# A change to a kernel

A Trainium2 kernel in raw Bass. Each change is traced through the code before it is run; then its result is given, and at the end why.

## The inputs

From the reference program:

~~~python
D_MODEL = 1024
BATCH = 1
SEQ = 1024
DEPTH = 2
GRID_W = 64
CTX_LEN = 256
RET_HEADS = 8
RET_DK = 64
RET_DV = 64
QK_WIDTH = RET_HEADS * RET_DK
RET_WIDTH = RET_HEADS * RET_DV
CONV_CH = 512
CONV_WIDTH = 31
MIX_WIDTH = RET_WIDTH + CONV_CH
D_FF = 4 * D_MODEL
CHUNK = 128
ROPE_BASE = 10000.0
LN_EPS = 1e-5
DEEPNORM_ALPHA = (2 * DEPTH) ** 0.25
DEEPNORM_BETA = (8 * DEPTH) ** -0.25
Q_OFF = 0
K_OFF = Q_OFF + QK_WIDTH
V_OFF = K_OFF + QK_WIDTH
G_OFF = V_OFF + RET_WIDTH
A_OFF = G_OFF + RET_WIDTH
B_OFF = A_OFF + CONV_CH
IN_WIDTH = B_OFF + CONV_CH
kernel_name = 'hybrid_retention_conformer_dit'
_drawn_inputs = setup_inputs
def setup_inputs(seed: int = 0) -> dict:
    key = jax.random.key(seed)
    ks = jax.random.split(key, 22)
    f32 = jnp.float32
    def nrm(k, shape, s):
        return jax.random.normal(k, shape, f32) * s
    base_rate = jnp.log(-jnp.log1p(-(2.0 ** (-5.0 - jnp.arange(RET_HEADS, dtype=f32)))))
    v_scale = jnp.ones((IN_WIDTH,), f32).at[V_OFF:G_OFF].set(DEEPNORM_BETA)
    return {
        'x': nrm(ks[0], (BATCH, SEQ, D_MODEL), 1.0),
        'c': nrm(ks[1], (BATCH, D_MODEL), 1.0),
        'ctx': nrm(ks[2], (BATCH, CTX_LEN, D_MODEL), 1.0),
        'c_ctx': nrm(ks[3], (D_MODEL,), 1.0),
        'w_ada': nrm(ks[4], (DEPTH, D_MODEL, 6 * D_MODEL), 0.5 * D_MODEL ** -0.5),
        'b_ada': nrm(ks[5], (DEPTH, 6 * D_MODEL), 0.01),
        'w_in': nrm(ks[6], (DEPTH, D_MODEL, IN_WIDTH), D_MODEL ** -0.5) * v_scale,
        'ret_log_rate_fwd': base_rate + nrm(ks[7], (DEPTH, RET_HEADS), 0.1),
        'ret_log_rate_bwd': base_rate + nrm(ks[8], (DEPTH, RET_HEADS), 0.1),
        'ret_gn_w': 1.0 + nrm(ks[9], (DEPTH, RET_WIDTH), 0.02),
        'ret_gn_b': nrm(ks[10], (DEPTH, RET_WIDTH), 0.02),
        'conv_w': nrm(ks[11], (DEPTH, CONV_WIDTH, CONV_CH), CONV_WIDTH ** -0.5),
        'conv_b': nrm(ks[12], (DEPTH, CONV_CH), 0.02),
        'conv_ln_w': 1.0 + nrm(ks[13], (DEPTH, CONV_CH), 0.02),
        'conv_ln_b': nrm(ks[14], (DEPTH, CONV_CH), 0.02),
        'w_out': nrm(ks[15], (DEPTH, MIX_WIDTH, D_MODEL), DEEPNORM_BETA * MIX_WIDTH ** -0.5),
        'ln1_w': 1.0 + nrm(ks[16], (DEPTH, D_MODEL), 0.02),
        'ln1_b': nrm(ks[17], (DEPTH, D_MODEL), 0.02),
        'w_ff1': nrm(ks[18], (DEPTH, D_MODEL, D_FF), D_MODEL ** -0.5),
        'w_ff2': nrm(ks[19], (DEPTH, D_FF, D_MODEL), DEEPNORM_BETA * D_FF ** -0.5),
        'ln2_w': 1.0 + nrm(ks[20], (DEPTH, D_MODEL), 0.02),
        'ln2_b': nrm(ks[21], (DEPTH, D_MODEL), 0.02),
    }
def setup_inputs(seed=0):
    import zlib
    import numpy as np
    out = dict(_drawn_inputs(seed))
    spreads = {}
    factors = {'b_ada': 6.312,
     'ret_log_rate_fwd': 22.648,
     'ret_log_rate_bwd': 22.712,
     'ret_gn_w': 41.925,
     'ret_gn_b': 41.938,
     'conv_b': 8.0,
     'conv_ln_w': 34.129,
     'conv_ln_b': 34.402}
    for name, (base, spread) in spreads.items():
        noise = np.random.default_rng([zlib.crc32(name.encode()), seed]).standard_normal(out[name].shape)
        drawn = base * np.exp(spread * noise) if base else spread * noise
        out[name] = jnp.asarray(drawn.astype(out[name].dtype))
    for name, factor in factors.items():
        out[name] = (out[name] * factor).astype(out[name].dtype)
    return out
~~~

## The kernel

This version passes the check below. Parts that the changes do not touch are left out, as marked.

~~~python
from contextlib import ExitStack
import numpy as np
import concourse.bass as bass
from concourse import mybir
from concourse.alu_op_type import AluOpType as ALU
F32 = mybir.dt.float32
F32R = mybir.dt.float32r
ACT = mybir.ActivationFunctionType
AX = mybir.AxisListType
P = 128
D = 1024
KT = D // P
DEPTH = 2
CTX_TILES, LAT_TILES = 2, 8
NT = CTX_TILES + LAT_TILES
NTOK = NT * P
HEADS, DK = 8, 64
PAIRS = HEADS // 2
CONV = 512
TAPS = 31
REACH = TAPS // 2
# ... lines 22 to 28 left out
BLK = 256
# ... lines 30 to 40 left out
UNIT_OF = {group: sum(2 if kind == "AB" else 4 for kind, _ in GROUPS[:i]) for i, group in enumerate(GROUPS)}
PROJ_BANKS = 3
# ... lines 43 to 46 left out
def conv_chain(layer):
    lat = len(chunks_of(layer)) - 2
    return [(tap, r) for r in (*range(lat, lat + 2), *range(lat)) for tap in range(TAPS)]
def mix_in_plan(layer):
    tiles = tiles_of(layer)
    runs = len(chunks_of(layer))
    steps = []
    for kind, i in GROUPS:
        if kind == "AB":
            steps += [(half, i, r) for r in range(runs) for half in "BA"]
        else:
            steps += [(kind, i, t) for t in range(NT)]
    def last_step(u):
        group = max((g for g in GROUPS if UNIT_OF[g] <= u), key=UNIT_OF.get)
        kind = group[0] if group[0] == "Q" else "BA"[u - UNIT_OF[group]]
        return max(n for n, st in enumerate(steps) if st[:2] == (kind, group[1]))
    loads = [(u, 0 if u < RING else last_step(u - RING)) for u in range(4, IN_UNITS + 4)]
# ... lines 64 to 74 stand in the diff
                if loads and loads[0][1] <= n:
                    plan.append(("load", loads.pop(0)[0]))
        if consumed and pieces:
            plan.append(("ada_load", *pieces[0]))
            consumed = False
# ... lines 80 to 120 stand in the diff
            ct, a = taps.pop(0)
            b = a
            while b < len(chain) and room > 0:
                room -= P * chunks_of(layer)[chain[b][1]][1] // 2
                b += 1
            plan.append(("taps", ct, a, b))
# ... lines 127 to 148 left out
    dist = i[None, :] - i[:, None]
    cols = np.stack([-(i + 1), -(P - i), -(P - 1 - i), -i], axis=1)
# ... lines 151 to 161 left out
def layer_counts(l):
    n = len(tiles_of(l))
    runs = len(chunks_of(l))
# ... lines 165 to 167 left out
    each = {
        1: "kdec_done mask_arg mask_exp zero_set",
        2: "dec_op one_added",
        n: "scaled cvt_done cnorm cn_var cn_pow conv_aff gn_cent gn_var gn_pow gn_norm mix_a mix_b mixtr_done "
           "cn_shift mix_hi mix_lo silu_g sq_done ln_var ln_pow ln_shift ln_act ln1_done ln2_var ln2_pow ln2_shift "
           "ln2_act ln2_done",
        n // 2: "ln_x ln_own ln2_x ln2_own",
# ... lines 175 to 189 stand in the diff
    for name in "y_done y_gated y_read".split():
# ... lines 191 to 196 stand in the diff
    es = ExitStack()
    with es:
# ... lines 199 to 206 left out
        cv_d = nc.dram_tensor("conv_columns", (DEPTH, 4, P, NTOK), F32, kind="Internal").ap()
        x_d = nc.dram_tensor("residual_rows", (LAT_TILES * P, D), F32, kind="Internal").ap()
# ... lines 209 to 218 left out
        KEEP, Y_SIZE = 656, 6400
        WORK = KEEP + NT * D + Y_SIZE
        work = sb("work", [P, WORK])
        def carver(at, limit):
            state = [at]
            def take(*shape):
# ... lines 225 to 228 left out
                if len(shape) == 2:
                    piece = piece.rearrange("p (a b) -> p a b", b=shape[1])
                elif len(shape) == 3:
                    piece = piece.rearrange("p (a b c) -> p a b c", b=shape[1], c=shape[2])
                return piece
            return take
        keep = carver(0, KEEP)
        ident = keep(P)
        expo = keep(4)
        neg_half = keep(16)
        decay = keep(2, HEADS)
# ... lines 240 to 246 stand in the diff
        bn = keep(2, 12)
        mv = keep(2, 2)
        rs = keep(2, 1)
        shift = keep(2, 1)
        cond = keep(KT, 2)
        cond_s = keep(KT, 2)
        gstat = keep(2, 3 * HEADS)
        XA = KEEP
# ... lines 255 to 281 stand in the diff
        gate_row = y(2, 512)
        g_in = y(2, 512)
# ... lines 284 to 293 left out
        H_AT = X_WORDS + 2 * W_WORDS
        ada_half = [plain[:, at + SLOTS:at + H_WORDS] for at in (H_AT, H_AT + H_WORDS)]
# ... lines 296 to 303 stand in the diff
        const_in, half_set = sem("const_in"), sem("half_set")
        cond_in, cond_ready = sem("cond_in"), sem("cond_ready")
# ... lines 306 to 311 left out
        counts, pairs = layer_counts(0)
        S = {name: sem(name) for name in counts}
# ... lines 314 to 321 left out
        BEFORE = [counted_before(l) for l in range(DEPTH)]
        PLANS = [mix_in_plan(l) for l in range(DEPTH)]
# ... lines 324 to 416 left out
        def project(pe, l, u0, t, out_ps, first_tile, last_tile, done, part=slice(0, 512)):
# ... lines 418 to 474 left out
        def ln_source_ready(eng, l, which, t_last):
# ... lines 476 to 479 left out
            else:
                eng.wait_ge(x_in[[CTX_TILES - 1, CTX_TILES + 3, NT - 1].index(t_last)], 16)
        def conv_ranges(l):
            lat = 2 * REACH + CTX_TILES * P
            runs = [(CTX_TILES * P, 512, lat), (CTX_TILES * P + 512, 512, lat + 512)]
            return ([(0, CTX_TILES * P, 0)] if l < DEPTH - 1 else []) + runs
        def has_query(l, t):
            return t in tiles_of(l)
        def queries_before(l, q):
            return sum(has_query(l, i % NT) for i in range(q))
# ... lines 490 to 495 stand in the diff
            sp.dma_start(ident, const_cols[:, 0:P]).then_inc(const_in, 16)
# ... lines 497 to 532 left out
            for l in range(DEPTH):
# ... lines 534 to 550 left out
                steps, plan = PLANS[l]
                q = 0
                R = len(conv_ranges(l))
                for a in plan:
                    if a[0] == "evac" and steps[a[1]][0] == "Q":
                        _, p, t = steps[a[1]]
                        if has_query(l, t):
                            sp.wait_ge(S["evac_q"], s0["evac_q"] + queries_before(l, q) + 1)
# ... lines 559 to 574 stand in the diff
                        ada_stored(a[1])
                        ada_bias_load(a[1])
                if l == 0:
                    ada_stored(ADA_OWN[-1] + 1)
# ... lines 579 to 585 stand in the diff
                    if j >= 2:
                        sp.wait_ge(S["z_read"], s0["z_read"] + j - 1)
                    if l:
                        src = x_d[(t - CTX_TILES) * P:(t - CTX_TILES + 1) * P, :]
                    elif t < CTX_TILES:
                        src = ctx[0, t * P:(t + 1) * P, :]
                    else:
                        src = x[0, (t - CTX_TILES) * P:(t - CTX_TILES + 1) * P, :]
                    sp.dma_start(X[:, t, :], src).then_inc(S["res_in"][j % 2], 16)
# ... lines 595 to 651 left out
        def _(pe):
# ... lines 653 to 673 left out
            for l in range(DEPTH):
# ... lines 675 to 709 left out
                for a in plan:
                    if a[0] == "proj":
# ... lines 712 to 715 left out
                        if steps[j][0] == "Q" and has_query(l, steps[j][2]):
                            pe.wait_ge(S["evac_q"], s0["evac_q"] + queries_before(l, qn[j + 1]))
                        elif steps[j][0] == "Q":
                            pe.wait_ge(S["v_ready"], s0["v_ready"] + qn[j + 1])
                        elif steps[j][0] == "B":
                            pe.wait_ge(S["sig_done"], s0["sig_done"] + bs[j + 1])
                        else:
                            pe.wait_ge(S["glu_done"], s0["glu_done"] + as_[j + 1])
# ... lines 724 to 755 stand in the diff
                        if k == 0:
# ... lines 757 to 759 left out
                ps_c, ps_z, ps_m = banks[4:6], banks[2:4], banks[0:2]
                for st in range(n + 3):
                    if st < n:
# ... lines 763 to 765 left out
                        elif st == 0:
                            pe.wait_ge(S["evac_q"], s0["evac_q"] + n * PAIRS)
# ... lines 768 to 774 stand in the diff
                        mm.then_inc(S["cvt_done"], 1)
# ... lines 776 to 868 left out
        def _(act):
# ... lines 870 to 891 left out
            for l in range(DEPTH):
# ... lines 893 to 913 left out
                for a in plan:
                    if a[0] == "load":
                        load(l, a[1])
                    elif a[0] == "ada_load":
                        _, s, k = a
                        act.wait_ge(ada_used, KT * s + k)
                        ada_piece_load(s, k)
                    elif a[0] == "masks":
                        act.wait_ge(S["small_in"], s0["small_in"] + (96 if l else 32))
                        nc.scalar.activation(decay, decay, ACT.Exp).then_inc(S["dec_op"], 1)
                        act.wait_ge(S["dec_op"], s0["dec_op"] + 1)
                        act.wait_ge(const_in, 32)
                        nc.scalar.activation(q_dec[:, :, 0], decay[:, 0, :], ACT.Exp, scale=expo[:, 0:1])
# ... lines 927 to 935 stand in the diff
                    elif a[0] == "evac":
                        i = a[1]
                        kind, p, t = steps[i]
                        ps = ps_proj[i % PROJ_BANKS]
                        if kind == "A":
                            continue
                        act.wait_ge(S["proj_done"], s0["proj_done"] + i + 1)
                        if kind == "B":
# ... lines 944 to 946 left out
                            nc.scalar.activation(sig[:, 0:w], ps[:, 0:w], ACT.Sigmoid).then_inc(S["sig_done"], 1)
                        else:
# ... lines 949 to 961 stand in the diff
                                    act.wait_ge(S["g_st"][q % 2], s0["g_st"] + 16 * (stored // 2))
                                nc.scalar.activation(g_out[:, q % 2, :], ps[:, 3 * P:4 * P], ACT.Copy).then_inc(S["evac_q"], 1)
                    elif a[0] == "post":
                        i = a[1]
                        kind, p, t = steps[i]
# ... lines 967 to 998 stand in the diff
                        act.wait_ge(S["g_in"][st % 2], s0["g_in"] + 16 * (st // 2 + 1))
# ... lines 1000 to 1005 left out
                        nc.scalar.activation(X[:, T[st], 512:D], banks[4 + st % 2][:, :], ACT.Identity,
                                             bias=shift[:, st % 2, :], scale=rs[:, st % 2, :]).then_inc(S["cnorm"], 1)
# ... lines 1008 to 1080 left out
        def _(pool):
# ... lines 1082 to 1085 left out
            for l in range(DEPTH):
                s0, T = BEFORE[l], tiles_of(l)
                n = len(T)
                for u in range(2 if l else 0, 4):
                    split_low(pool, l, u)
# ... lines 1091 to 1097 stand in the diff
                    if a[0] == "load":
                        split_low(pool, l, a[1])
                    elif a[0] == "evac" and steps[a[1]][0] == "Q":
                        _, p, t = steps[a[1]]
                        if q == 0:
                            pool.wait_ge(S["rope_in"], s0["rope_in"] + 32)
                            pool.wait_ge(S["kdec_done"], s0["kdec_done"] + 1)
                        pool.wait_ge(S["qk_ready"], s0["qk_ready"] + q + 1)
                        if q >= 2:
                            pool.wait_ge(S["u_done"], s0["u_done"] + q - 1)
                        src = qk_raw[:, q % 2, :].rearrange("p (h f e) -> p h f e", h=4, e=2)
                        dst = qk_rot[:, q % 2, :].rearrange("p (h f e) -> p h f e", h=4, e=2)
                        tmp = rot_tmp.rearrange("p (h f e) -> p h f e", h=4, e=2)
                        if not has_query(l, t):
                            src, dst, tmp = (piece[:, 2:] for piece in (src, dst, tmp))
                        half = [P, 4 if has_query(l, t) else 2, DK // 2]
                        cos = rope[:, t, 0, :].unsqueeze(1).to_broadcast(half)
                        sin = rope[:, t, 1, :].unsqueeze(1).to_broadcast(half)
                        if q:
                            pool.wait_ge(S["rot_done"], s0["rot_done"] + 2 * q)
                        for e in range(2):
                            nc.gpsimd.tensor_tensor(dst[:, :, :, e], src[:, :, :, e], cos, ALU.mult).then_inc(S["rot_part"], 1)
                            nc.gpsimd.tensor_tensor(tmp[:, :, :, e], src[:, :, :, 1 - e], sin, ALU.mult).then_inc(S["rot_part"], 1)
# ... lines 1121 to 1134 stand in the diff
                        pool.wait_ge(S["cn_var"], s0["cn_var"] + st + 1)
                        nc.gpsimd.tensor_tensor(rs[:, st % 2, :], mv[:, st % 2, 1:2], neg_half[:, 0:1], ALU.pow).then_inc(S["cn_pow"], 1)
                        pool.wait_ge(S["gn_var"], s0["gn_var"] + st + 1)
                        nc.gpsimd.tensor_tensor(gstat[:, st % 2, 2 * HEADS:], gstat[:, st % 2, HEADS:2 * HEADS], neg_half[:, 0:HEADS], ALU.pow).then_inc(S["gn_pow"], 1)
                        o = X[:, T[st], 0:512]
                        if st == 0:
                            pool.wait_ge(S["rows_in"], s0["rows_in"] + 96)
# ... lines 1142 to 1186 left out
        def _(dve):
# ... lines 1188 to 1225 left out
            for l in range(DEPTH):
                s0, T = BEFORE[l], tiles_of(l)
                n = len(T)
                for s in range(0 if l else ADA_FIRST):
# ... lines 1230 to 1232 left out
                    last = nc.vector.tensor_scalar(columns, turned, float(s), None, ALU.add)
# ... lines 1234 to 1240 left out
                mid = REACH + CTX_TILES * P
                nc.vector.memset(u_t[:, :, mid:mid + 2 * REACH], 0.0)
                link(nc.vector.memset(u_t[:, :, UT - REACH:UT], 0.0))
                steps, plan = PLANS[l]
# ... lines 1245 to 1252 stand in the diff
                        _, ct, r = steps[i]
                        t0, nt = chunks_of(l)[r]
                        dve.wait_ge(S["proj_done"], s0["proj_done"] + i + 1)
                        dve.wait_ge(S["sig_done"], s0["sig_done"] + as_[i] + 1)
                        if ct >= 2:
                            dve.wait_ge(S["conv_op"], s0["conv_op"] + (ct - 1) * TAPS * R)
                        at = REACH + t0 * P + (2 * REACH if t0 >= CTX_TILES else 0)
                        nc.vector.tensor_tensor(u_t[:, ct % 2, at:at + nt * P], ps_proj[i % PROJ_BANKS][:, 0:nt * P], sig[:, 0:nt * P], ALU.mult).then_inc(S["glu_done"], 1)
                    elif a[0] == "ada_row":
                        ada_bias(a[1])
                    elif a[0] == "masks":
# ... lines 1264 to 1267 left out
                        for h in range(HEADS):
                            link(nc.vector.tensor_scalar(masks[:, h, :], dist[:, 1, :], decay[:, 1, h:h + 1], None, ALU.mult))
                            last = nc.vector.scalar_tensor_tensor(masks[:, h, :], dist[:, 0, :], decay[:, 0, h:h + 1], masks[:, h, :], ALU.mult, ALU.add)
                            if h < HEADS - 1:
                                link(last)
                        last.then_inc(S["mask_arg"], 1)
                        dve.wait_ge(S["mask_exp"], s0["mask_exp"] + 1)
                        link(nc.vector.scalar_tensor_tensor(masks, masks, K_SCALE, ident_s.unsqueeze(1).to_broadcast([P, HEADS, P]), ALU.mult, ALU.add))
                    elif a[0] == "scan":
                        p = a[1]
                        base = 2 * NT * p
# ... lines 1279 to 1315 stand in the diff
                        if (ct, a0) == (0, 0):
                            dve.wait_ge(S["conv_in"], s0["conv_in"] + 80)
                        if a0 == 0:
# ... lines 1319 to 1326 stand in the diff
                            acc_ps = ps_conv[:, 0:w]
                            if tap == 0:
                                if ct or i:
                                    dve.wait_ge(S["conv_op"], before)
# ... lines 1331 to 1337 stand in the diff
                        t, par = T[st], st % 2
                        ps = banks[4 + par]
                        o = X[:, t, 0:512].rearrange("p (h e) -> p h e", h=HEADS)
                        xc = X[:, t, 512:D]
                        mean, var, rstd = (gstat[:, par, i * HEADS:(i + 1) * HEADS] for i in range(3))
# ... lines 1343 to 1480 left out
~~~

## The check

Each version is built for the chip and then run in the instruction-level simulator with its race detector on. The run must end, and the outputs must be finite and agree with the reference within bounds. A version can fail by a data race, a semaphore race, a deadlock, NaN or inf, wrong values, a read of memory that it has not written, or a refusal by the build. The simulator fills memory that was never written with NaN and refuses most reads of bytes that still belong to an earlier tile.

## Change 1, to the kernel above

~~~diff
--- before.py
+++ after.py
@@ -64,11 +64,11 @@
     chain = conv_chain(layer)
     group_end = {last_step(UNIT_OF[g] + (1 if g[0] == "AB" else 3)) for g in GROUPS}
     plan, evacs, posts, ready = [], list(range(len(steps))), [i for i, st in enumerate(steps) if st[0] == "Q"], []
-    scored, valued, scanned, evac_at, taps = set(), set(), set(), {}, []
+    valued, evac_at, taps, to_score, to_attend = set(), {}, [], [], []
     n = 0
     pieces = [(s, k) for s in (() if layer else ADA_OWN) for k in range(KT)]
     finished, stored, pause, consumed = [], [], 2, False
-    while n < len(steps) or posts or len(valued) < PAIRS * len(tiles) or pieces or finished or stored:
+    while n < len(steps) or posts or to_score or to_attend or len(valued) < PAIRS * len(tiles) or pieces or finished or stored:
         if n < len(steps):
             plan.append(("proj", n))
             for k in range(2 if n in group_end else 1):
@@ -80,41 +80,39 @@
         if finished:
             plan.append(("ada_row", finished[0]))
             stored.append((finished.pop(0), n))
-        now = ready[:1] if ready and ready[0] in scored else []
-        if n < len(steps):
-            for p, t in now:
-                plan.append(("values", p, t))
-                valued.add(ready.pop(0))
-            if ready:
-                plan.append(("scores", *ready[0]))
-                scored.add(ready[0])
-        else:
-            following = [x for x in ready if x not in scored][:1]
-            for x in following:
-                plan.append(("scores", *x))
-                scored.add(x)
-            for p, t in now:
-                plan.append(("values", p, t))
-                valued.add(ready.pop(0))
+        scores_now, to_score = to_score, []
+        attend_now, to_attend = to_attend, []
+        tail = n > len(steps) + 1
+        for p, t in ready[:1]:
+            plan.append(("values", p, t, tail, scores_now[0] if scores_now and not tail else None))
+            valued.add(ready.pop(0))
         while evacs and evacs[0] <= n:
             kind, p, t = steps[evacs[0]]
-            if kind == "Q" and p and t in tiles and (p - 1, t) not in valued:
-                break
             if kind == "A":
                 assert all(ct > p - 2 for ct, _ in taps)
                 if t == runs - 1:
                     taps.append((p, 0))
             plan.append(("evac", evacs[0]))
             evac_at[evacs.pop(0)] = n
-        k = 0
-        while posts and k < 2 and evac_at.get(posts[0], n) < n:
+        post_now = None
+        if posts and evac_at.get(posts[0], n) < n:
             kind, p, t = steps[posts[0]]
-            plan.append(("post", posts.pop(0)))
-            k += 1
+            if not p or t not in tiles or (p - 1, t) in valued:
+                post_now = posts.pop(0)
+        for p, t in attend_now:
+            plan.append(("attend", p, t, post_now))
+        if post_now is not None:
+            kind, p, t = steps[post_now]
+            plan.append(("post", post_now, attend_now[0] if attend_now else None))
+            if t in tiles:
+                to_score.append((p, t))
             if t == NT - 1:
                 plan.append(("scan", p))
                 assert not p or all((p - 1, u) in valued for u in tiles)
                 ready += [(p, u) for u in tiles]
+        for p, t in scores_now:
+            plan.append(("scores", p, t))
+            to_attend.append((p, t))
         width = 4 * P if n >= len(steps) or steps[n][0] == "Q" else chunks_of(layer)[steps[n][2]][1] * P
         room = 3 * width
         while taps and room > 0:
@@ -175,15 +173,15 @@
     }
     counts = {name: k for k, names in each.items() for name in names.split()}
     counts.update(
-        small_in=96 if l else 32, mod2_in=64, conv_in=80, rope_in=32, rows_in=96, gate_in=64, gate2_in=32, ln2_in=32, cv_st=64,
+        small_in=96 if l else 32, mod2_in=64, conv_in=80, rope_in=32, rows_in=96, gate_in=64, gate2_in=32, ln2_in=32,
         tr_in=t_in + t_mlp, hi_in=t_in + t_mlp, mod_in=t_in + t_mlp, split_in=t_in + t_mlp, gn_aff=2 * n,
         proj_done=2 * conv_steps + q_tiles, post_evac=ret_steps,
         sig_done=conv_steps, glu_done=conv_steps, conv_op=4 * TAPS * runs, scan_op=2 * NT * PAIRS,
         rot_part=4 * q_tiles, rot_done=2 * q_tiles,
         z_done=2 * n, z_read=2 * n)
-    for name in "qk_ready v_ready vdec_done u_done u_evac".split():
+    for name in "qk_ready v_ready ksc_done u_done u_evac".split():
         counts[name] = q_tiles
-    for name in "evac_q qd_done sd_done score_done prob_done val_done comb_a comb_b comb_done".split():
+    for name in "evac_q qsc_done sd_done score_done prob_done att_done att_evac val_done comb_done".split():
         counts[name] = ret_steps
     for name in "h_done relu_done h_sq h_high h_split".split():
         counts[name] = hidden
@@ -191,6 +189,7 @@
         counts[name] = shares
     pairs = {"g_st": 8 * ret_steps, "o_st": 8 * ret_steps}
     pairs.update({name: 8 * n for name in "o_in g_in cv_in res_in".split()})
+    pairs["cv_st"] = 32 * runs
     return counts, pairs
 def build(nc, x, c, ctx, c_ctx, w_ada, b_ada, w_in, rate_f, rate_b, gn_w, gn_b, conv_w, conv_b,
           cln_w, cln_b, w_out, ln1_w, ln1_b, w_ff1, w_ff2, ln2_w, ln2_b, const_cols, const_rope, out):
@@ -240,7 +239,7 @@
         q_dec = keep(HEADS, 2)
         k_dec = keep(HEADS, 2)
         k_dec_raw = keep(HEADS, 2)
-        c_dec = keep(2, PAIRS)
+        c_dec = keep(HEADS)
         cw = keep(4, TAPS)
         cb = keep(4)
         modc = keep(4, 2, KT)
@@ -255,27 +254,27 @@
         YA = XA + NT * D
         X = work[:, XA:YA].rearrange("p (t d) -> p t d", d=D)
         m = carver(XA, WORK)
-        v_sb = m(NT, P)
-        qk_t = m(NT, 2, P)
-        kv_u = m(NT, 2, DK)
-        state = m(NT, 2, DK)
+        qd_t = m(NT, 2 * P)
+        o_intra = m(NT, P)
+        kv_u = m(NT, P)
+        state = m(NT, P)
         u_t = m(2, UT)
-        acc = m(NTOK)
+        acc = m(2, 4 * P)
         rope = m(NT, 2, DK // 2)
         masks = m(HEADS, P)
+        v_sb = m(4, P)
+        k_t = m(2, P)
         qk_raw = m(2, 2 * P)
         qk_rot = m(2, 2 * P)
         rot_tmp = m(2 * P)
-        v_dec = m(2 * P)
+        k_sc = m(2 * P)
         g_out = m(2, P)
         probs = m(2, 2 * P)
-        diag_both = m(8 * P)
-        q_diag = diag_both[:, 0:4 * P].rearrange("p (a b) -> p a b", a=2)
-        s_diag = diag_both[:, 4 * P:].rearrange("p (a b) -> p a b", a=2)
-        inter = m(2 * P)
+        q_diag = m(2, 2 * P)
+        s_both = m(2, P)
         o_out = m(2, P)
         sig = m(512)
-        dist = inter.rearrange("p (a b) -> p a b", b=P)
+        dist = o_intra[:, 0:2, :]
         ident_s = o_out[:, 0, :]
         y = carver(YA, WORK)
         rows = y(4, 512)
@@ -296,8 +295,9 @@
         ada_b = [work[:, WORK - 2 * P:WORK], plain[:, ADA_PIECES_FIRST * D:ADA_PIECES_FIRST * D + 2 * P]]
         banks = [es.enter_context(nc.psum_tensor(f"bank{i}", [P, 512], F32)) for i in range(8)]
         ps_proj = banks[0:PROJ_BANKS]
-        ps_tr, ps_u = banks[4][:, 0:2 * P], banks[4][:, 2 * P:]
-        ps_sc, ps_o = banks[5][:, 0:2 * P], banks[6]
+        ps_tr = banks[4]
+        ps_sc = banks[5][:, 0:2 * P]
+        ps_u, ps_att = banks[6][:, 0:P], banks[6][:, P:2 * P]
         ps_conv, ps_ada = banks[3], banks[7]
         raw_in = [sem(f"raw_in{i}") for i in range(2)]
         w_high, w_ready, w_used = sem("w_high"), sem("w_ready"), sem("w_used")
@@ -490,6 +490,11 @@
         def row_of(l, p, t):
             T = tiles_of(l)
             return p * len(T) + T.index(t)
+        F_ORDER = list(range(NT))
+        B_ORDER = [1, 0] + list(range(NT - 1, CTX_TILES - 1, -1))
+        HALVES = [(slice(0, DK), F_ORDER), (slice(DK, P), B_ORDER)]
+        def ps_value(l, r, tail):
+            return banks[r % 3][:, 0:P] if tail else banks[5][:, 2 * P:3 * P]
         block = es.enter_context(nc.Block())
         @block.sync
         def _(sp):
@@ -559,16 +564,18 @@
                             sp.dma_start(g_d[l, t * P:(t + 1) * P, p * P:(p + 1) * P], g_out[:, q % 2, :]).then_inc(S["g_st"][q % 2], 16)
                         q += 1
                     if a[0] == "values":
-                        _, p, t = a
+                        _, p, t, _, _ = a
                         r = row_of(l, p, t)
                         sp.wait_ge(S["comb_done"], s0["comb_done"] + r + 1)
                         sp.dma_start(o_d[l, t * P:(t + 1) * P, p * P:(p + 1) * P], o_out[:, r % 2, :]).then_inc(S["o_st"][r % 2], 16)
                     if a[0] == "taps":
                         _, ct, a0, a1 = a
-                        if a1 == TAPS * R:
-                            sp.wait_ge(S["conv_op"], s0["conv_op"] + (ct + 1) * TAPS * R)
-                            c0 = conv_ranges(l)[0][0]
-                            sp.dma_start(cv_d[l, ct, :, c0:], acc[:, c0:]).then_inc(S["cv_st"], 16)
+                        for k in range(R):
+                            if a0 < TAPS * (k + 1) <= a1:
+                                g = ct * R + k
+                                at, w, _ = conv_ranges(l)[conv_chain(l)[TAPS * k][1]]
+                                sp.wait_ge(S["conv_op"], s0["conv_op"] + (g + 1) * TAPS)
+                                sp.dma_start(cv_d[l, ct, :, at:at + w], acc[:, g % 2, 0:w]).then_inc(S["cv_st"][g % 2], 16)
                     if a[0] == "ada_row":
                         ada_store(a[1])
                     if a[0] == "ada_bias" and a[1] in ADA_OWN:
@@ -579,7 +586,7 @@
                 for par in range(2):
                     sp.wait_ge(S["g_st"][par], s0["g_st"] + 16 * (n * PAIRS // 2))
                     sp.wait_ge(S["o_st"][par], s0["o_st"] + 16 * (n * PAIRS // 2))
-                sp.wait_ge(S["cv_st"], s0["cv_st"] + 64)
+                    sp.wait_ge(S["cv_st"][par], s0["cv_st"] + 32 * R)
                 def residual(j):
                     t = T[j]
                     sp.wait_ge(S["mixtr_done"], s0["mixtr_done"] + j + 1)
@@ -724,32 +731,62 @@
                         project_step(i)
                     elif a[0] == "post":
                         q = qn[a[1]]
+                        _, p, t = steps[a[1]]
                         pe.wait_ge(S["rot_done"], s0["rot_done"] + 2 * (q + 1))
-                        pe.wait_ge(S["vdec_done"], s0["vdec_done"] + q + 1)
+                        pe.wait_ge(S["ksc_done"], s0["ksc_done"] + q + 1)
+                        pe.wait_ge(S["v_ready"], s0["v_ready"] + q + 1)
                         if q:
                             pe.wait_ge(S["u_evac"], s0["u_evac"] + q)
                         src = qk_rot[:, q % 2, :]
-                        if has_query(l, steps[a[1]][2]):
-                            for h in range(2):
-                                nc.tensor.transpose(ps_tr[:, h * P:(h + 1) * P], src[:, h * P:(h + 1) * P], ident)
-                        nc.tensor.matmul(ps_u[:, 0:2 * P], src[:, P:2 * P], v_dec, start=True, stop=True).then_inc(S["u_done"], 1)
+                        if has_query(l, t):
+                            pe.wait_ge(S["qsc_done"], s0["qsc_done"] + row_of(l, p, t) + 1)
+                            for i, piece in enumerate((src, qk_raw[:, q % 2, :])):
+                                for h in range(2):
+                                    nc.tensor.transpose(ps_tr[:, (2 * i + h) * P:(2 * i + h + 1) * P], piece[:, h * P:(h + 1) * P], ident)
+                        attended = sum(1 for b in plan[:plan.index(a)] if b[0] == "attend" and b[3] != a[1])
+                        if attended:
+                            pe.wait_ge(S["att_evac"], s0["att_evac"] + attended)
+                        for h in range(2):
+                            mm = nc.tensor.matmul(ps_u[:, h * DK:(h + 1) * DK], k_sc[:, h * P:(h + 1) * P], v_sb[:, q % 4, h * DK:(h + 1) * DK], start=True, stop=True)
+                        mm.then_inc(S["u_done"], 1)
                     elif a[0] == "scores":
                         _, p, t = a
                         r = row_of(l, p, t)
-                        pe.wait_ge(S["qd_done"], s0["qd_done"] + r + 1)
+                        pe.wait_ge(S["post_evac"], s0["post_evac"] + r + 1)
                         if r:
                             pe.wait_ge(S["prob_done"], s0["prob_done"] + r)
-                        nc.tensor.matmul(ps_sc[:, 0:2 * P], qk_t[:, t, 1, :], q_diag[:, r % 2, :], start=True, stop=True).then_inc(S["score_done"], 1)
+                        earlier = [b for b in plan[:plan.index(a)] if b[0] == "values" and b[4] != (p, t) and not b[3]]
+                        if earlier:
+                            pe.wait_ge(S["comb_done"], s0["comb_done"] + len(earlier))
+                        nc.tensor.matmul(ps_sc[:, 0:2 * P], k_t[:, r % 2, :], q_diag[:, r % 2, :], start=True, stop=True).then_inc(S["score_done"], 1)
+                    elif a[0] == "attend":
+                        _, p, t, _ = a
+                        r, q = row_of(l, p, t), p * NT + t
+                        pe.wait_ge(S["prob_done"], s0["prob_done"] + r + 1)
+                        if r:
+                            pe.wait_ge(S["att_evac"], s0["att_evac"] + r)
+                        posted = sum(1 for b in plan[:plan.index(a)] if b[0] == "post")
+                        if posted:
+                            pe.wait_ge(S["u_evac"], s0["u_evac"] + posted)
+                        for h in range(2):
+                            mm = nc.tensor.matmul(ps_att[:, h * DK:(h + 1) * DK], probs[:, r % 2, h * P:(h + 1) * P], v_sb[:, q % 4, h * DK:(h + 1) * DK], start=True, stop=True)
+                        mm.then_inc(S["att_done"], 1)
                     elif a[0] == "values":
-                        _, p, t = a
+                        _, p, t, tail, _ = a
                         r = row_of(l, p, t)
-                        pe.wait_ge(S["prob_done"], s0["prob_done"] + r + 1)
                         pe.wait_ge(S["sd_done"], s0["sd_done"] + r + 1)
-                        if r:
-                            pe.wait_ge(S["comb_b"], s0["comb_b"] + r)
+                        if tail:
+                            pe.wait_ge(S["evac_q"], s0["evac_q"] + n * PAIRS)
+                            pe.wait_ge(S["comb_done"], s0["comb_done"] + r - 2)
+                        else:
+                            if r:
+                                pe.wait_ge(S["comb_done"], s0["comb_done"] + r)
+                            scored = sum(1 for b in plan[:plan.index(a)] if b[0] == "scores")
+                            if scored:
+                                pe.wait_ge(S["prob_done"], s0["prob_done"] + scored)
                         for h in range(2):
-                            nc.tensor.matmul(ps_o[:, h * DK:(h + 1) * DK], probs[:, r % 2, h * P:(h + 1) * P], v_sb[:, t, h * DK:(h + 1) * DK], start=True, stop=True)
-                        nc.tensor.matmul(ps_o[:, P:3 * P], qk_t[:, t, 0, :], s_diag[:, r % 2, :], start=True, stop=True).then_inc(S["val_done"], 1)
+                            mm = nc.tensor.matmul(ps_value(l, r, tail)[:, h * DK:(h + 1) * DK], qd_t[:, t, h * P:(h + 1) * P], s_both[:, r % 2, h * DK:(h + 1) * DK], start=True, stop=True)
+                        mm.then_inc(S["val_done"], 1)
                     elif a[0] == "ada":
                         _, s, k = a
                         pe.wait_ge(piece_in, 32 * (KT * (s - ADA_FIRST) + k + 1))
@@ -768,7 +805,8 @@
                             pe.wait_ge(S["post_evac"], s0["post_evac"] + n * PAIRS)
                             pe.wait_ge(S["u_evac"], s0["u_evac"] + NT * PAIRS)
                             pe.wait_ge(S["prob_done"], s0["prob_done"] + n * PAIRS)
-                            pe.wait_ge(S["comb_b"], s0["comb_b"] + n * PAIRS)
+                            pe.wait_ge(S["comb_done"], s0["comb_done"] + n * PAIRS)
+                            pe.wait_ge(S["att_evac"], s0["att_evac"] + n * PAIRS)
                             pe.wait_ge(S["conv_op"], s0["conv_op"] + 4 * TAPS * len(chunks))
                         for ct in range(4):
                             mm = nc.tensor.transpose(ps_c[st % 2][:, ct * P:(ct + 1) * P], cv_in[:, st % 2, ct, :], ident)
@@ -927,9 +965,8 @@
                         nc.scalar.activation(q_dec[:, :, 1], decay[:, 1, :], ACT.Exp, scale=expo[:, 1:2])
                         nc.scalar.activation(k_dec_raw[:, :, 0], decay[:, 0, :], ACT.Exp, scale=expo[:, 2:3])
                         nc.scalar.activation(k_dec_raw[:, :, 1], decay[:, 1, :], ACT.Exp, scale=expo[:, 3:4])
-                        for h in range(2):
-                            rows64 = slice(h * DK, (h + 1) * DK)
-                            last = nc.scalar.activation(c_dec[rows64, :, :], decay[rows64, :, h::2], ACT.Exp, scale=-float(P))
+                        for d, (half, _) in enumerate(HALVES):
+                            last = nc.scalar.activation(c_dec[half, :], decay[half, d, :], ACT.Exp, scale=-float(P))
                         last.then_inc(S["dec_op"], 1)
                         act.wait_ge(S["mask_arg"], s0["mask_arg"] + 1)
                         nc.scalar.activation(masks, masks, ACT.Exp).then_inc(S["mask_exp"], 1)
@@ -949,13 +986,13 @@
                             q = qn[i]
                             if q >= 2:
                                 act.wait_ge(S["rot_done"], s0["rot_done"] + 2 * (q - 1))
+                                act.wait_ge(S["u_done"], s0["u_done"] + q - 1)
                             own = slice(0 if has_query(l, t) else P, 2 * P)
                             nc.scalar.activation(qk_raw[:, q % 2, own], ps[:, own], ACT.Copy).then_inc(S["qk_ready"], 1)
-                            if p:
-                                act.wait_ge(S["vdec_done"], s0["vdec_done"] + q - NT + 1)
-                                if t in T:
-                                    act.wait_ge(S["val_done"], s0["val_done"] + row_of(l, p - 1, t) + 1)
-                            nc.scalar.activation(v_sb[:, t, :], ps[:, 2 * P:3 * P], ACT.Copy).then_inc(S["v_ready"], 1)
+                            if q >= 4:
+                                act.wait_ge(S["u_done"], s0["u_done"] + q - 3)
+                                act.wait_ge(S["att_done"], s0["att_done"] + queries_before(l, q - 3))
+                            nc.scalar.activation(v_sb[:, q % 4, :], ps[:, 2 * P:3 * P], ACT.Copy).then_inc(S["v_ready"], 1)
                             if has_query(l, t):
                                 stored = queries_before(l, q)
                                 if stored >= 2:
@@ -967,32 +1004,38 @@
                         q = qn[i]
                         act.wait_ge(S["u_done"], s0["u_done"] + q + 1)
                         if has_query(l, t):
-                            nc.scalar.activation(qk_t[:, t, :, :], ps_tr.rearrange("p (a b) -> p a b", b=P), ACT.Copy).then_inc(S["post_evac"], 1)
+                            r = row_of(l, p, t)
+                            if r >= 2:
+                                act.wait_ge(S["score_done"], s0["score_done"] + r - 1)
+                            if p:
+                                act.wait_ge(S["val_done"], s0["val_done"] + row_of(l, p - 1, t) + 1)
+                            nc.scalar.activation(k_t[:, r % 2, :], ps_tr[:, P:2 * P], ACT.Copy)
+                            for h in range(2):
+                                r64 = slice(h * DK, (h + 1) * DK)
+                                nc.scalar.activation(q_diag[r64, r % 2, h * P:(h + 1) * P], ps_tr[r64, 0:P], ACT.Copy)
+                            nc.scalar.activation(qd_t[:, t, :], ps_tr[:, 2 * P:], ACT.Copy).then_inc(S["post_evac"], 1)
                         if p:
                             act.wait_ge(S["scan_op"], s0["scan_op"] + 2 * NT * p)
-                        for h in range(2):
-                            r64 = slice(h * DK, (h + 1) * DK)
-                            last = nc.scalar.activation(kv_u[r64, t, :, :], ps_u[r64, h * P:(h + 1) * P].rearrange("p (a b) -> p a b", b=DK), ACT.Copy)
+                        for half, order in HALVES:
+                            last = nc.scalar.activation(kv_u[half, order.index(t), :], ps_u[half, :], ACT.Copy)
                         last.then_inc(S["u_evac"], 1)
-                    elif a[0] == "scores":
-                        _, p, t = a
+                    elif a[0] == "attend":
+                        _, p, t, beside = a
                         r = row_of(l, p, t)
-                        if r >= 2:
-                            act.wait_ge(S["score_done"], s0["score_done"] + r - 1)
-                        act.wait_ge(S["post_evac"], s0["post_evac"] + r + 1)
-                        for h in range(2):
-                            r64 = slice(h * DK, (h + 1) * DK)
-                            last = nc.scalar.activation(q_diag[r64, r % 2, h * P:(h + 1) * P], qk_t[r64, t, 0, :], ACT.Copy)
-                        last.then_inc(S["qd_done"], 1)
+                        act.wait_ge(S["att_done"], s0["att_done"] + r + 1)
+                        if beside is not None:
+                            act.wait_ge(S["u_done"], s0["u_done"] + qn[beside] + 1)
+                        if p:
+                            act.wait_ge(S["comb_done"], s0["comb_done"] + row_of(l, p - 1, t) + 1)
+                        nc.scalar.activation(o_intra[:, t, :], ps_att, ACT.Copy).then_inc(S["att_evac"], 1)
                     elif a[0] == "values":
-                        _, p, t = a
+                        _, p, t, _, _ = a
                         r = row_of(l, p, t)
                         act.wait_ge(S["scan_op"], s0["scan_op"] + 2 * NT * (p + 1))
                         if r >= 2:
                             act.wait_ge(S["val_done"], s0["val_done"] + r - 1)
-                        for h in range(2):
-                            r64 = slice(h * DK, (h + 1) * DK)
-                            last = nc.scalar.activation(s_diag[r64, r % 2, h * P:(h + 1) * P].rearrange("p (a b) -> p a b", b=DK), state[r64, t, :, :], ACT.Copy)
+                        for half, order in HALVES:
+                            last = nc.scalar.activation(s_both[half, r % 2, :], state[half, order.index(t), :], ACT.Copy)
                         last.then_inc(S["sd_done"], 1)
                 for st in range(n + 2):
                     if st < n:
@@ -1091,7 +1134,7 @@
                 pool.wait_ge(S["split_in"], s0["split_in"] + N_IN0)
                 if l:
                     pool.wait_ge(x_st, 32)
-                nc.gpsimd.memset(diag_both, 0.0).then_inc(S["zero_set"], 1)
+                nc.gpsimd.memset(q_diag, 0.0).then_inc(S["zero_set"], 1)
                 steps, plan = PLANS[l]
                 q = 0
                 for a in plan:
@@ -1121,14 +1164,18 @@
                         pool.wait_ge(S["rot_part"], s0["rot_part"] + 4 * (q + 1))
                         nc.gpsimd.tensor_tensor(dst[:, :, :, 0], dst[:, :, :, 0], tmp[:, :, :, 0], ALU.subtract).then_inc(S["rot_done"], 1)
                         nc.gpsimd.tensor_tensor(dst[:, :, :, 1], dst[:, :, :, 1], tmp[:, :, :, 1], ALU.add).then_inc(S["rot_done"], 1)
-                        pool.wait_ge(S["v_ready"], s0["v_ready"] + q + 1)
+                        pool.wait_ge(S["rot_done"], s0["rot_done"] + 2 * (q + 1))
                         if q:
                             pool.wait_ge(S["u_done"], s0["u_done"] + q)
                         kd = k_dec_raw if (l == DEPTH - 1 and t < CTX_TILES) else k_dec
                         by_head = [P, 2, 2, DK]
-                        nc.gpsimd.tensor_tensor(v_dec.rearrange("p (h d e) -> p h d e", h=2, d=2),
-                                                v_sb[:, t, :].rearrange("p (h e) -> p h e", h=2).unsqueeze(2).to_broadcast(by_head),
-                                                kd[:, 2 * p:2 * p + 2, :].unsqueeze(3).to_broadcast(by_head), ALU.mult).then_inc(S["vdec_done"], 1)
+                        scaled = [(k_sc, P, kd, "ksc_done")]
+                        if has_query(l, t):
+                            scaled.append((qk_raw[:, q % 2, :], 0, q_dec, "qsc_done"))
+                        for to, at, dec, done in scaled:
+                            nc.gpsimd.tensor_tensor(to.rearrange("p (h d e) -> p h d e", h=2, d=2),
+                                                    qk_rot[:, q % 2, at:at + P].rearrange("p (h e) -> p h e", h=2).unsqueeze(2).to_broadcast(by_head),
+                                                    dec[:, 2 * p:2 * p + 2, :].unsqueeze(3).to_broadcast(by_head), ALU.mult).then_inc(S[done], 1)
                         q += 1
                 for st in range(n + 1):
                     if st < n:
@@ -1245,8 +1292,6 @@
                 qn, bs, as_ = ([sum(st[0] == kind for st in steps[:i]) for i in range(len(steps) + 1)] for kind in "QBA")
                 runs = conv_ranges(l)
                 R = len(runs)
-                F_ORDER = list(range(NT))
-                B_ORDER = [1, 0] + list(range(NT - 1, CTX_TILES - 1, -1))
                 for a in plan:
                     if a[0] == "evac" and steps[a[1]][0] == "A":
                         i = a[1]
@@ -1279,37 +1324,31 @@
                         dve.wait_ge(S["u_evac"], s0["u_evac"] + NT * (p + 1))
                         if p:
                             dve.wait_ge(S["sd_done"], s0["sd_done"] + n * p)
-                        nc.vector.memset(state[:, F_ORDER[0], 0, :], 0.0).then_inc(S["scan_op"], 1)
-                        nc.vector.memset(state[:, B_ORDER[0], 1, :], 0.0).then_inc(S["scan_op"], 1)
+                        for h in range(2):
+                            nc.vector.memset(state[:, 0, h * DK:(h + 1) * DK], 0.0).then_inc(S["scan_op"], 1)
                         for k in range(1, NT):
-                            for d, order in enumerate((F_ORDER, B_ORDER)):
-                                dve.wait_ge(S["scan_op"], s0["scan_op"] + base + 2 * k + d - 1)
-                                nc.vector.scalar_tensor_tensor(state[:, order[k], d, :], state[:, order[k - 1], d, :], c_dec[:, d, p:p + 1],
-                                                               kv_u[:, order[k - 1], d, :], ALU.mult, ALU.add).then_inc(S["scan_op"], 1)
+                            for h in range(2):
+                                dve.wait_ge(S["scan_op"], s0["scan_op"] + base + 2 * k + h - 1)
+                                cols = slice(h * DK, (h + 1) * DK)
+                                nc.vector.scalar_tensor_tensor(state[:, k, cols], state[:, k - 1, cols], c_dec[:, 2 * p + h:2 * p + h + 1],
+                                                               kv_u[:, k - 1, cols], ALU.mult, ALU.add).then_inc(S["scan_op"], 1)
                     elif a[0] == "scores":
                         _, p, t = a
                         r = row_of(l, p, t)
                         dve.wait_ge(S["score_done"], s0["score_done"] + r + 1)
                         if r >= 2:
-                            dve.wait_ge(S["val_done"], s0["val_done"] + r - 1)
+                            dve.wait_ge(S["att_done"], s0["att_done"] + r - 1)
                         nc.vector.tensor_tensor(probs[:, r % 2, :], ps_sc[:, 0:2 * P], masks[:, 2 * p:2 * p + 2, :].rearrange("p a b -> p (a b)"), ALU.mult).then_inc(S["prob_done"], 1)
                     elif a[0] == "values":
-                        _, p, t = a
+                        _, p, t, tail, beside = a
                         r = row_of(l, p, t)
                         dve.wait_ge(S["val_done"], s0["val_done"] + r + 1)
-                        if r:
-                            dve.wait_ge(S["comb_done"], s0["comb_done"] + r)
-                        by_dir = inter.rearrange("p (h d e) -> p h d e", h=2, d=2)
-                        nc.vector.tensor_tensor(inter.rearrange("p (a e) -> p a e", e=DK), ps_o[:, P:3 * P].rearrange("p (a e) -> p a e", e=DK),
-                                                q_dec[:, 2 * p:2 * p + 2, :].rearrange("p a b -> p (a b)").unsqueeze(2).to_broadcast([P, 4, DK]), ALU.mult).then_inc(S["comb_a"], 1)
-                        dve.wait_ge(S["comb_a"], s0["comb_a"] + r + 1)
-                        nc.vector.tensor_tensor(by_dir[:, :, 0, :], ps_o[:, 0:P].rearrange("p (h e) -> p h e", h=2),
-                                                by_dir[:, :, 0, :], ALU.add).then_inc(S["comb_b"], 1)
-                        dve.wait_ge(S["comb_b"], s0["comb_b"] + r + 1)
+                        if beside:
+                            dve.wait_ge(S["score_done"], s0["score_done"] + row_of(l, *beside) + 1)
+                        dve.wait_ge(S["att_evac"], s0["att_evac"] + r + 1)
                         if r >= 2:
                             dve.wait_ge(S["o_st"][r % 2], s0["o_st"] + 16 * (r // 2))
-                        nc.vector.tensor_tensor(o_out[:, r % 2, :].rearrange("p (h e) -> p h e", h=2), by_dir[:, :, 0, :],
-                                                by_dir[:, :, 1, :], ALU.add).then_inc(S["comb_done"], 1)
+                        nc.vector.tensor_tensor(o_out[:, r % 2, :], ps_value(l, r, tail), o_intra[:, t, :], ALU.add).then_inc(S["comb_done"], 1)
                     elif a[0] == "taps":
                         _, ct, a0, a1 = a
                         chain = conv_chain(l)
@@ -1319,8 +1358,9 @@
                             dve.wait_ge(S["glu_done"], s0["glu_done"] + (ct + 1) * R)
                         for i in range(a0, a1):
                             (tap, r), before = chain[i], s0["conv_op"] + ct * TAPS * R + i
-                            if i == TAPS - 1 and ct:
-                                dve.wait_ge(S["cv_st"], s0["cv_st"] + 16 * ct)
+                            g = ct * R + i // TAPS
+                            if tap == TAPS - 1 and g >= 2:
+                                dve.wait_ge(S["cv_st"][g % 2], s0["cv_st"] + 16 * (g // 2))
                             at, w, src = runs[r]
                             taps_in = u_t[:, ct % 2, src + tap:src + tap + w]
                             wcol = cw[:, ct, tap:tap + 1]
@@ -1331,7 +1371,7 @@
                                 nc.vector.tensor_scalar(acc_ps, taps_in, wcol, cb[:, ct:ct + 1], ALU.mult, ALU.add).then_inc(S["conv_op"], 1)
                             else:
                                 dve.wait_ge(S["conv_op"], before)
-                                into = acc[:, at:at + w] if tap == TAPS - 1 else acc_ps
+                                into = acc[:, g % 2, 0:w] if tap == TAPS - 1 else acc_ps
                                 nc.vector.scalar_tensor_tensor(into, taps_in, wcol, acc_ps, ALU.mult, ALU.add).then_inc(S["conv_op"], 1)
                 for st in range(n + 3):
                     if st < n:
~~~

### Trace

1. Hunks in order.
 - Plan: `scored`/`scanned` go; `to_score` and `to_attend` come in; one post per trip; `values` carries `tail` and a beside-score.
 - Counts: `ksc_done`, `qsc_done`, `att_done`, `att_evac` replace `vdec_done`, `qd_done`, `comb_a`, `comb_b`; `cv_st` becomes a pair.
 - Buffers: `qd_t`, `o_intra`, `k_t`, `k_sc`, `s_both` are new; `v_sb` becomes a ring of 4; `acc` becomes two 512-word slots; `dist` aliases `o_intra`.
 - PSUM: `ps_tr` takes bank 4; `ps_sc` and values share bank 5; `ps_u` and `ps_att` share bank 6; tail values use banks 0-2.
 - SP: stores per conv run. PE: post, scores, attend, values. ACT: `c_dec`, evac, post, attend, values. Pool: `k_sc` and scaled q. DVE: scan, probs, one combine, taps.

2. Space in `m`, limit 17296-656 = 16640 words. With UT = 15+256+30+1024+15 = 1340, the new sum is 2560+1280+1280+1280+2680+1024+640+1024+512+256+512+512+256+256+256+512+512+256+256+512 = 16376 words, or 65504 of 66560 bytes. The old sum is also 16376. The end, 656+16376 = 17032, stays below `ada_b` at 17040. It fits.

3. Mathematics. `k_sc` holds k times `kd` as (h, d, e), so `ps_u` for head h has rows (d, e) and 64 value columns. `kv_u[half, order.index(t), :]` places the forward half at rows 0-63 and the backward half at 64-127. `c_dec[half]` is `exp(-P*decay[half, d])`, one column per head, and the scan reads column 2p+h. `qd_t` is the transpose of q times `q_dec` in the same (d, e) rows, so the K=128 product adds both directions. `probs` as lhsT [key, query] times v gives the intra part. The sum equals the old three-part combine.

4. Does the plan put any wait before its producer? Take contiguous Q steps: evac q in trip q, post q in q+1, scores in q+2, attend in q+3. ACT evac q waits `u_done` q-1, which is post q-2 in trip q-1. For q>=4 it waits post q-4 (trip q-3) and attend q-4 (trip q-1). All are earlier. Example q=10 with all tiles queried: slot 2, `u_done` 9 and `att_done` queries_before(7)=7, hence attends 0-6. Pair p's post t wants (p-1,t) valued; values for p-1 begin one trip after its last post, N+2, and post (p,0) also falls in N+2 after the values entry. With eight query tiles in layer 1 they come sooner relative to their posts. No lag accumulates.

5. Bank 6. Could ACT read one half while PE writes the other? Attend on PE waits `att_evac` r and `u_evac` of every post planned before it. Post waits `u_evac` q and every attend except the one beside it. For that one, ACT `attend` waits `u_done` of the beside post before reading, so PE has finished both writes. The next PE write waits for both reads. PE's post needs nothing that ACT issues after that attend, so the pairing cannot lock. Each `start=True` clears bits rather than data, as the Trainium skill's PSUM page states, and no group here accumulates across matmuls.

6. Bank 5. Values wait `comb_done` r and `prob_done` for all planned scores. Scores wait `prob_done` r and `comb_done` for earlier values, leaving out the one naming it. DVE then waits `score_done` for that beside tile before reading values. PE's scores need `post_evac` from the previous trip, while DVE is held only at this trip's values. The intermediate PE attend uses `prob_done` from the previous trip's scores. No cycle closes.

7. Tail. `n > len(steps)+1`: with Q last, the last post is in trip len, its score in len+1, and tail values begin at len+2. No score is left to pair. Bank r%3 waits `evac_q` = n*PAIRS and `comb_done` r-2, so r-3 has been read. r=37 uses bank 1 and needs 35 combines, rows 0-34. If an AB group came last, `evac_q` would not cover DVE's GLU reads; `GROUPS` is among the lines left out, but the threshold itself fits Q last. Later banks 0-2 follow the `comb_done` n*PAIRS wait in PE order.

8. Rings. `qk_raw` is rewritten by Pool after `rot_done` 2(q+1), transposed after `qsc_done`, and overwritten by ACT after `u_done` q-1. `k_sc` waits `u_done` q. `k_t` and `q_diag` wait `score_done` r-1, hence score r-2. `qd_t` waits `val_done` for (p-1,t). `o_intra` waits `comb_done` for (p-1,t), planned at least two trips earlier. `probs` waits attend r-2. `s_both` waits value r-2. `state` waits `sd_done` n*p and `kv_u` waits `scan_op` 2*NT*p. `q_dec` is newly read by Pool; `kdec_done` is awaited at q=0, and its producer is not printed.

9. Conv stores. Layer 0 has R=3, chain order 1,2,0, g from 0 to 11: six stores per parity, 96 = 32*3. Layer 1 has g 0-7: four per parity, 64 = 32*2. DVE at g=2 waits `cv_st[0]` 16 only when writing `acc`; at g=11 it waits `cv_st[1]` 80, five earlier stores. SP derives the range from `conv_chain(l)[TAPS * k][1]`, so offset and slot agree. The separate parity semaphores keep two stores from filling one count.

10. Moved aliases. Old `dist` sat at offset 15352, beyond X (10240 words). New `dist` sits at 2560, inside X tile 2, and `rope` moves from 10360 to 10104, overlapping the last 136 words of X tile 9. Could a constant load land while X still holds the layer's input, or while it is being stored? The loads are among the left-out SP lines. Pool's memset in the same area waits `split_in` N_IN0 and, for l, `x_st` 32, so that region is already gated on the input pass; whether SP waits likewise is not printed. Nothing printed shows a failure. Within the phase, `o_intra` is first written after `att_done`, which follows `prob_done`, itself issued by DVE after the masks that read `dist`.

11. Zeroing. `q_diag` alone needs zeros now; `s_both` is fully written by both halves. PE's first post waits `rot_done` from Pool work queued behind the memset, and ACT's diagonal write follows `u_done`. The wait on `zero_set` itself is unprinted.

12. Weighing. No printed wait is short and no cycle was found. The riskiest new access is the paired attend and post in bank 6, closed by `act.wait_ge(S["u_done"], s0["u_done"] + qn[beside] + 1)`. The residual risk is the moved `dist` and `rope` bytes, which would show as a data race if their load is not gated on X. The forecast is a pass.

Verdict before the run: it passes the check (chance of passing: 69 in 100).

### Result

The version passed the check. It also gave the right result on a Trainium2 chip.

## Why change 1 passed

A near version failed with a data race:

~~~text
PsumBankConflict: PSUM bank conflict (core 0): Activation READ(bank5) and the earlier DVE READ(bank5) both use PSUM bank 5, partitions 0-31, and nothing orders them: the earlier instruction is DVE instruction #135 and engine Activation is only synchronized with DVE instructions through #117.
Prior Instruction I-15491 : DVE TensorTensor wait:S[score_done]>=1 out=[dt.float32@work_set+14984:[[17296, 128], [1, 256]]] in=[dt.float32@bank5_set:[[512, 128], [1, 256]], dt.float32@work_set+11400:[[17296, 128], [1, 256]]] op=AluOpType.mult  update:S[prob_done]++1
[cut]
~~~

From that version to this one (the hunks that bear on the fault; 3 others are left out):

~~~diff
--- before.py
+++ after.py
@@ -295,6 +297,6 @@
         ps_proj = banks[0:PROJ_BANKS]
         ps_tr = banks[4]
-        ps_sc, ps_u = banks[5][:, 0:2 * P], banks[5][:, 2 * P:3 * P]
-        ps_att = banks[6][:, P:2 * P]
+        ps_sc = banks[5][:, 0:2 * P]
+        ps_u, ps_att = banks[6][:, 0:P], banks[6][:, P:2 * P]
         ps_conv, ps_ada = banks[3], banks[7]
         raw_in = [sem(f"raw_in{i}") for i in range(2)]
@@ -493,5 +495,5 @@
         HALVES = [(slice(0, DK), F_ORDER), (slice(DK, P), B_ORDER)]
         def ps_value(l, r, tail):
-            return (banks[r % 3] if tail else banks[6])[:, 0:P]
+            return banks[r % 3][:, 0:P] if tail else banks[5][:, 2 * P:3 * P]
         block = es.enter_context(nc.Block())
         @block.sync
@@ -742,7 +744,7 @@
                                 for h in range(2):
                                     nc.tensor.transpose(ps_tr[:, (2 * i + h) * P:(2 * i + h + 1) * P], piece[:, h * P:(h + 1) * P], ident)
-                        scored = sum(1 for b in plan[:plan.index(a)] if b[0] == "scores")
-                        if scored:
-                            pe.wait_ge(S["prob_done"], s0["prob_done"] + scored)
+                        attended = sum(1 for b in plan[:plan.index(a)] if b[0] == "attend" and b[3] != a[1])
+                        if attended:
+                            pe.wait_ge(S["att_evac"], s0["att_evac"] + attended)
                         for h in range(2):
                             mm = nc.tensor.matmul(ps_u[:, h * DK:(h + 1) * DK], k_sc[:, h * P:(h + 1) * P], v_sb[:, q % 4, h * DK:(h + 1) * DK], start=True, stop=True)
@@ -754,16 +756,17 @@
                         if r:
                             pe.wait_ge(S["prob_done"], s0["prob_done"] + r)
-                        posted = sum(1 for b in plan[:plan.index(a)] if b[0] == "post" and b[2] != (p, t))
-                        pe.wait_ge(S["u_evac"], s0["u_evac"] + posted)
+                        earlier = [b for b in plan[:plan.index(a)] if b[0] == "values" and b[4] != (p, t) and not b[3]]
+                        if earlier:
+                            pe.wait_ge(S["comb_done"], s0["comb_done"] + len(earlier))
                         nc.tensor.matmul(ps_sc[:, 0:2 * P], k_t[:, r % 2, :], q_diag[:, r % 2, :], start=True, stop=True).then_inc(S["score_done"], 1)
                     elif a[0] == "attend":
-                        _, p, t = a
+                        _, p, t, _ = a
                         r, q = row_of(l, p, t), p * NT + t
                         pe.wait_ge(S["prob_done"], s0["prob_done"] + r + 1)
                         if r:
                             pe.wait_ge(S["att_evac"], s0["att_evac"] + r)
-                        earlier = [b for b in plan[:plan.index(a)] if b[0] == "values" and b[4] != (p, t) and not b[3]]
-                        if earlier:
-                            pe.wait_ge(S["comb_done"], s0["comb_done"] + len(earlier))
+                        posted = sum(1 for b in plan[:plan.index(a)] if b[0] == "post")
+                        if posted:
+                            pe.wait_ge(S["u_evac"], s0["u_evac"] + posted)
                         for h in range(2):
                             mm = nc.tensor.matmul(ps_att[:, h * DK:(h + 1) * DK], probs[:, r % 2, h * P:(h + 1) * P], v_sb[:, q % 4, h * DK:(h + 1) * DK], start=True, stop=True)
@@ -779,7 +782,7 @@
                             if r:
                                 pe.wait_ge(S["comb_done"], s0["comb_done"] + r)
-                            attended = sum(1 for b in plan[:plan.index(a)] if b[0] == "attend")
-                            if attended:
-                                pe.wait_ge(S["att_evac"], s0["att_evac"] + attended)
+                            scored = sum(1 for b in plan[:plan.index(a)] if b[0] == "scores")
+                            if scored:
+                                pe.wait_ge(S["prob_done"], s0["prob_done"] + scored)
                         for h in range(2):
                             mm = nc.tensor.matmul(ps_value(l, r, tail)[:, h * DK:(h + 1) * DK], qd_t[:, t, h * P:(h + 1) * P], s_both[:, r % 2, h * DK:(h + 1) * DK], start=True, stop=True)
@@ -1001,6 +1004,4 @@
                         q = qn[i]
                         act.wait_ge(S["u_done"], s0["u_done"] + q + 1)
-                        if a[2]:
-                            act.wait_ge(S["score_done"], s0["score_done"] + row_of(l, *a[2]) + 1)
                         if has_query(l, t):
                             r = row_of(l, p, t)
@@ -1020,7 +1021,9 @@
                         last.then_inc(S["u_evac"], 1)
                     elif a[0] == "attend":
-                        _, p, t = a
+                        _, p, t, beside = a
                         r = row_of(l, p, t)
                         act.wait_ge(S["att_done"], s0["att_done"] + r + 1)
+                        if beside is not None:
+                            act.wait_ge(S["u_done"], s0["u_done"] + qn[beside] + 1)
                         if p:
                             act.wait_ge(S["comb_done"], s0["comb_done"] + row_of(l, p - 1, t) + 1)
@@ -1342,5 +1345,5 @@
                         dve.wait_ge(S["val_done"], s0["val_done"] + r + 1)
                         if beside:
-                            dve.wait_ge(S["att_done"], s0["att_done"] + row_of(l, *beside) + 1)
+                            dve.wait_ge(S["score_done"], s0["score_done"] + row_of(l, *beside) + 1)
                         dve.wait_ge(S["att_evac"], s0["att_evac"] + r + 1)
                         if r >= 2:
~~~

The weak place is banks 5 and 6, each holding two live results. The skill's PSUM page states that ScalarE and VectorE reading one bank × quadrant collide, even at disjoint columns, so ordering PE against each reader is not enough.

In the near version `ps_sc` and `ps_u` shared bank 5: DVE multiplies scores out of it and ACT copies `ps_u`. ACT's post waited on `score_done`, which shows only that PE has written, not that DVE has read. The message shows this: DVE's read, which updates `prob_done`, against an ACT read of bank 5. The ACT instruction is not named; the post's `kv_u` copy is likely. Its bank 6 mixed readers too, with `ps_att` for ACT and values for DVE (not run to a message).

Here `ps_u, ps_att = banks[6][:, 0:P], banks[6][:, P:2 * P]` gives bank 6 to ACT alone, and `ps_value` returns `banks[5][:, 2 * P:3 * P]`, so bank 5 is read by DVE alone outside the tail. PE's paired writes finish before the first read: `u_done` of `beside` for ACT, `score_done` of `beside` for DVE. Later writes wait on `att_evac`, `u_evac`, `comb_done` and `prob_done`.

The trace in hindsight. The forecast was right. Steps 5 and 6 decided it: they order PE's writes against the reads of banks 6 and 5. Neither asks whether ACT and DVE read one bank together, the hazard the near version hit; their facts imply the answer, one reading engine per bank.

Step 10 is false in "Pool's memset in the same area": `q_diag` starts at word 14840 of `m`, past X's 10240 words, so that memset shows nothing about the gating of `dist` at 2560 or `rope` at 10104.

Steps 7, 8, 10 and 11 rested partly on left-out lines: `GROUPS`, the `kdec_done` producer, the constant loads and the `zero_set` wait. The simulator pass settles these for its race detector and values; the correct chip run found no harm.

To carry over. When a change packs two PSUM results into one bank, list which engine reads each: if ScalarE reads one and VectorE the other, a wait on PE's completion does not order the two reads.
